# A change to a kernel

A Trainium2 kernel in raw Bass. Each change is traced through the code before it is run; then its result is given, and at the end why.

## The inputs

From the reference program:

~~~python
D_MODEL = 1024
BATCH = 1
SEQ = 2048
DEPTH = 1
N_MIXERS = 2
NORM_EPS = 1e-6
GLA_HEADS = 4
GLA_DK = D_MODEL // 2
GLA_DV = D_MODEL
GLA_DK_HEAD = GLA_DK // GLA_HEADS
GLA_DV_HEAD = GLA_DV // GLA_HEADS
GLA_RANK = 16
GLA_TAU = 16.0
GLA_CHUNK = 64
GLA_IN = 2 * GLA_DK + GLA_DV + GLA_RANK + GLA_DV
DSW_HEADS = 16
DSW_HEAD_DIM = D_MODEL // DSW_HEADS
DSW_WIDTH = DSW_HEADS * DSW_HEAD_DIM
DSW_GROUPS = ((128, 1), (512, 4), (2048, 16))
N_GROUPS = len(DSW_GROUPS)
DSW_IN = N_GROUPS * 3 * DSW_WIDTH + DSW_WIDTH
REL_BUCKETS = 32
REL_MAX_DIST = 2048
D_MIX = D_MODEL
M_HEADS = 4
M_DH = 96
M_W = M_HEADS * M_DH
M_CHUNK = 64
M_CONV = 4
A_HEADS = 6
A_KV = 2
A_DH = 64
A_W = A_HEADS * A_DH
A_KVW = A_KV * A_DH
WINDOW = 128
S_HEADS = 4
S_DH = 64
S_W = S_HEADS * S_DH
S_BLOCK = 128
EPS = 1e-6
SPLITS = (M_W, M_W, M_HEADS, M_HEADS, M_W,
          A_W, A_KVW, A_KVW, A_W,
          S_W, S_W, S_W, S_W)
N_IN = int(sum(SPLITS))
_drawn_inputs = setup_inputs
def setup_inputs(seed=0):
    out = dict(first_inputs(seed))
    for name, value in second_inputs(seed + 1).items():
        if name != "x":
            out[name + "_2"] = value
    return out
def setup_inputs(seed=0):
    import zlib
    import numpy as np
    out = dict(_drawn_inputs(seed))
    spreads = {}
    factors = {'g_post_2': 4.102,
     'm_conv_b_2': 6.072,
     'm_b_i_2': 64.0,
     'm_b_f_2': 24.224,
     'm_norm_g_2': 5.266,
     'm_skip_2': 8.0,
     'a_sinks_2': 25.303}
    for name, (base, spread) in spreads.items():
        noise = np.random.default_rng([zlib.crc32(name.encode()), seed]).standard_normal(out[name].shape)
        drawn = base * np.exp(spread * noise) if base else spread * noise
        out[name] = __import__('jax').numpy.asarray(drawn.astype(out[name].dtype))
    for name, factor in factors.items():
        out[name] = (out[name] * factor).astype(out[name].dtype)
    return out
~~~

## The kernel

This version passes the check below. Parts that the changes do not touch are left out, as marked.

~~~python
from contextlib import ExitStack
import concourse.bass as bass
from concourse import mybir
ALU = mybir.AluOpType
ACT = mybir.ActivationFunctionType
AX = mybir.AxisListType
F32 = mybir.dt.float32
BF16 = mybir.dt.bfloat16
U32 = mybir.dt.uint32
P = 128
S = 2048
D = 1024
T = 128
NT = S // T
# ... lines 15 to 21 left out
NC = T // CH
# ... lines 23 to 30 left out
    def done(self, ins):
        self.n += 1
        ins.then_inc(self.sem, 1)
        self.eng.wait_ge(self.sem, self.base + self.n)
# ... lines 35 to 44 left out
def gla_phase(nc, x, c, ada_w, ada_b, ada_b_cols, norm_g, w_in, w_alpha, b_alpha, norm_h, w_out, final_g, x1,
              w_all, h_hi, h_lo, mod, all_in, w_2, c_2_row, w_mod_t, b_mod_2, g_pre_2, w2_hi, w2_lo):
    with ExitStack() as ctx:
# ... lines 48 to 60 left out
        def carve(n):
            at = used[0]
# ... lines 63 to 67 left out
        qT, kT = carve(512), carve(512)
# ... lines 69 to 81 left out
        ident = sb("ident", [P, P])
# ... lines 83 to 101 left out
        banks = [ctx.enter_context(nc.psum_tensor(f"g_bank{b}", [P, 512], F32)) for b in range(8)]
        G0, G1, TR, A, O0, O1, KV0, KV1 = banks
# ... lines 104 to 121 left out
        def slot(j):
# ... lines 123 to 132 left out
        def _(sp):
            def wait(name, v):
                if not (isinstance(v, int) and v <= 0):
                    sp.wait_ge(s[name], v)
# ... lines 137 to 156 left out
            def load_piece(j):
                if j >= N_SIDE:
                    return
                if splits(j):
                    rows, cs = w2_piece(split_no(j))
                    sp.dma_start(slot(j), w_2[rows, cs]).then_inc(piece_in[j % 2], 16)
# ... lines 163 to 217 left out
        def _(pool):
            pool.memset(ones[:], 1.0).then_inc(s["pool_pre"], 1)
            pool.memset(ident[:], 0.0).then_inc(s["pool_pre"], 1)
# ... lines 221 to 235 left out
            def tile(i):
                pool.wait_ge(s["silu_arg"], i + 1)
                pool.tensor_tensor(r_sb.rearrange("p (h e) -> p h e", h=GH), r_sb.rearrange("p (h e) -> p h e", h=GH),
                                   nh_row[:].unsqueeze(1).broadcast_to([P, GH, GDV]), ALU.mult).then_inc(s["r_gained"], 1)
# ... lines 240 to 251 left out
        def _(act):
            def wait(name, v):
                if not (isinstance(v, int) and v <= 0):
                    act.wait_ge(s[name], v)
# ... lines 256 to 259 left out
            act.activation(c_t, c_col, ACT.Exp, scale=-1.0).then_inc(s["c_silu"], 1)
            def x_stats(i, par, half, link, squares=r_sb):
# ... lines 262 to 265 left out
                act.activation(rsx, lnx, ACT.Exp, scale=-0.5).then_inc(s["x_stat"], 1)
# ... lines 267 to 270 left out
            def y_tail(i, link):
# ... lines 272 to 275 left out
                act.activation(rsy, lny, ACT.Exp, scale=-0.5).then_inc(s["y_stat"], 1)
# ... lines 277 to 282 left out
            def piece_highs(jobs):
                for j in jobs:
                    if splits(j):
# ... lines 286 to 289 left out
                        act.activation(piece_hi[:, p % 2, :], slot(j), ACT.Copy).then_inc(s["piece_high"], 1)
            def c2_silu():
                e2 = piece[:, 0:D]
                act.wait_ge(s["c2_in"], 16)
                act.activation(e2, c2_row, ACT.Relu, bias=floor_col).then_inc(s["c2_link"], 1)
                act.wait_ge(s["c2_link"], 1)
                act.activation(e2, e2, ACT.Exp, scale=-1.0, bias=floor_col).then_inc(s["c2_link"], 1)
                act.wait_ge(s["c2_link"], 2)
                act.activation(e2, e2, ACT.Ln, bias=one_col).then_inc(s["c2_link"], 1)
                act.wait_ge(s["c2_link"], 3)
                act.activation(e2, e2, ACT.Exp, scale=-1.0).then_inc(s["c2_link"], 1)
            def tile(i, par, half, first=False, last=False):
# ... lines 302 to 307 left out
                act.activation(qT, G0[:], ACT.Copy).then_inc(s["q_copied"], 1)
# ... lines 309 to 311 left out
                act.activation(tmp, tmp, ACT.Ln, bias=one_col).then_inc(s["gate_act"], 1)
                act.wait_ge(s["k_done"], i + 1)
                act.activation(kT, G0[:], ACT.Copy).then_inc(s["k_copied"], 1)
# ... lines 315 to 318 left out
                act.activation(e_q, tmp, ACT.Exp, scale=1.0 / TAU).then_inc(s["exp_q_done"], 1)
                act.activation(e_k, tmp, ACT.Exp, scale=-1.0 / TAU).then_inc(s["exp_k_done"], 1)
                act.activation(e_l, e_l, ACT.Exp, scale=1.0 / TAU).then_inc(s["exp_l_done"], 1)
                wait("o_done", i)
                act.activation(e_b, lg, ACT.Exp, scale=1.0 / TAU).then_inc(s["exp_b_done"], 1)
# ... lines 324 to 335 left out
                act.activation(klT, TR[:], ACT.Copy).then_inc(s["klT_copied"], 1)
# ... lines 337 to 347 left out
                act.activation(sg, sg, ACT.Ln, bias=one_col).then_inc(s["silu_ln"], 1)
# ... lines 349 to 354 left out
                act.activation(rso, lno, ACT.Exp, scale=-0.5).then_inc(s["o_stat"], 1)
                act.wait_ge(s["silu_arg"], i + 1)
                act.activation(sg, sg, ACT.Exp).then_inc(s["silu_exp"], 1)
# ... lines 358 to 375 left out
        def _(dve):
            def wait(name, v):
                if not (isinstance(v, int) and v <= 0):
                    dve.wait_ge(s[name], v)
# ... lines 380 to 408 left out
            def pieces(jobs):
                for j in jobs:
# ... lines 411 to 414 left out
                    else:
# ... lines 416 to 418 left out
                        at = slot(j)[:, 0:512]
                        ins = dve.scalar_tensor_tensor(at, at, 1.0, c2_row[:, q % 2 * 512:(q % 2 + 1) * 512], ALU.mult, ALU.mult,
                                                       accum_out=mod_part[:, q:q + 1])
                    ins.then_inc(s["piece_done"], 1)
            def modulation_2():
# ... lines 424 to 426 left out
                dve.tensor_tensor(mod[:].unsqueeze(2), halves[:, :, 0:1], halves[:, :, 1:2], ALU.add).then_inc(s["mod_2_done"], 1)
                dve.wait_ge(s["mod_2_done"], 1)
                dve.tensor_tensor(mod[:], mod[:], b2_col, ALU.add).then_inc(s["mod_2_done"], 1)
# ... lines 430 to 432 left out
            def h_low(i):
                dve.wait_ge(s["h_hi_done"], i + 1)
                dve.wait_ge(s["hf_done"], 2 * (i + 1))
                dve.tensor_tensor(h_lo[:].rearrange("p k t -> p (k t)"), xn[:],
                                  h_hi[:].rearrange("p k t -> p (k t)"), ALU.subtract).then_inc(s["h_lo_done"], 1)
# ... lines 438 to 443 left out
            def y_add(i, par, between):
                wait("x1_out", 16 * i)
                for n, bank in enumerate((G1, TR)):
# ... lines 447 to 450 left out
                    dve.tensor_tensor(xo[:, half], xo[:, half], xs[:, par, half], ALU.add).then_inc(s["x2_done"], 1)
# ... lines 452 to 456 left out
            DVE_LINKS = 4
# ... lines 458 to 467 left out
            def tile(i, par, first=False, last=False):
# ... lines 469 to 471 left out
                dve.tensor_tensor(lg.rearrange("p (h t) -> p h t", h=GH), A[:].rearrange("p (h t) -> p h t", h=GH),
                                  bal_col.unsqueeze(2).broadcast_to([P, GH, T]), ALU.add).then_inc(s["gate_in"], 1)
# ... lines 474 to 491 left out
                dve.tensor_tensor(e_k, kT, e_k, ALU.mult).then_inc(s["scores_in"], 1)
                dve.wait_ge(s["exp_l_done"], i + 1)
                dve.tensor_tensor(e_l, kT, e_l, ALU.mult).then_inc(s["scores_in"], 1)
# ... lines 495 to 518 left out
                if not last:
                    dve.wait_ge(s["kv_done"], i + 1)
                    dve.wait_ge(s["eb_scaled"], i + 1)
                    old, new = st[par], st[1 - par]
# ... lines 523 to 526 left out
                    ins.then_inc(s["state_done"], 1)
                dve.wait_ge(s["silu_ln"], i + 1)
                dve.scalar_tensor_tensor(sg, r_sb, 0.0, sg, ALU.min, ALU.subtract).then_inc(s["silu_arg"], 1)
# ... lines 530 to 541 left out
            def low(kb):
                dve.wait_ge(s["w_hi"], kb + 1)
                dve.tensor_tensor(wi_lo[:, kb, :], stage[:, (KB + kb) % NS, :], wi_hi[:, kb, :],
                                  ALU.subtract).then_inc(s["w_lo"], 1)
# ... lines 546 to 574 left out
        def _(pe):
            def wait(name, v):
                if not (isinstance(v, int) and v <= 0):
                    pe.wait_ge(s[name], v)
# ... lines 579 to 586 left out
            def by_feature(out, c0, width, name):
                cs = slice(c0, c0 + width)
                mm3(out, [(wi_hi[:, kb, cs], wi_lo[:, kb, cs], h_hi[:, kb, :], h_lo[:, kb, :]) for kb in range(KB)], name)
# ... lines 590 to 637 left out
            def tile(i, par, first=False, last=False):
# ... lines 639 to 678 left out
                if not last:
                    pe.wait_ge(s["klT_copied"], i + 1)
                    wait("state_done", i)
# ... lines 682 to 684 left out
                    ins.then_inc(s["kv_done"], 1)
                wait("state_done", i)
# ... lines 687 to 703 left out
MH, MD = 4, 96
MW = MH * MD
# ... lines 706 to 708 left out
AH, AKV, AD = 6, 2, 64
AG = AH // AKV
AW = AH * AD
WINDOW = 128
SH, SD = 4, 64
SW = SH * SD
FROW = 32
PARTS = [("i", MH), ("pad", FROW - MH), ("f", MH), ("u", MW), ("mz", MW), ("aq", AW), ("ak", AKV * AD), ("mv", MW),
         ("av", AKV * AD), ("az", AW), ("sq", SW), ("sk", SW), ("sz", SW), ("sv", SW)]
C0 = {n: sum(w for _, w in PARTS[:k]) for k, (n, _) in enumerate(PARTS)}
# ... lines 719 to 730 left out
def mix_phase(nc, x1, w_all, h_hi, h_lo, mod, all_in, g_pre, conv_w, conv_b, wq, wk, b_i, b_f, norm_h, skip, sinks,
              ym_d, ya_d, sq_d, sk_d, sv_d, sz_d, gate_d):
    with ExitStack() as ctx:
# ... lines 734 to 739 left out
        def carve(n, dt=F32):
            at = used[0]
# ... lines 742 to 752 left out
        va, vw = carve3(MH, MD + 1), carve3(MH, MD + 1)
        qT, kT, k_tok = carve3(MH, T), carve3(MH, T), carve3(MH, MD)
        dx = carve3(MH, T)
        C_st = [carve3(MH, MD + 1) for _ in range(NC)]
# ... lines 757 to 759 left out
        aq = carve3(AG, T)
        ak, av = carve3(2, T), carve(AKV * AD)
        av_hl = carve(2 * 3 * AKV * AD, BF16).rearrange("p (v s n) -> p v s n", v=2, s=3)
        sc = carve3(AH, 2 * T)
# ... lines 764 to 771 left out
        bias = carve3(AH, 2 * T)
        maskneg = sb("maskneg", [P, T])
        ident, ones = sb("ident", [P, P]), sb("ones", [P, 1])
# ... lines 775 to 783 left out
        at = [0]
# ... lines 785 to 792 left out
        g_col, x_col, carry = col(MH), col(3 * MH), col(MH)
        w_col, s_col, n_col = x_col[:, 0:MH], x_col[:, MH:2 * MH], x_col[:, 2 * MH:3 * MH]
        dn, rd, ssh, lnh, rsh = col(MH), col(MH), col(MH), col(MH), col(MH)
        snk, mx, ngm, es, sm, rs_a = (col(AH) for _ in range(6))
        banks = [ctx.enter_context(nc.psum_tensor(f"m_bank{b}", [P, 512], F32)) for b in range(8)]
        G0, G1, TR, B3, B4, B5, B6, B7 = banks
        names = ("w_zeroed max_rows_done consts_in pool_pre consts_ready bias_ready scale_ready gate_out "
                 "x_stat xn_done xT_done hf_done h_hi_done h_lo_done "
                 "gates_done gates_read gate_abs u_done u_copied mz_done mz_read aqk_done aqk_copied tv_done tv_copied "
                 "cols_done neg_max_done cols_exp az_done az_read qk_done qk_copied ktok_turned ktok_copied sqk_done sqk_copied "
                 "qk_scores dx_arg dx_exp dx_done kv_done state_done sz_done sz_read inter_done intra_done "
# ... lines 804 to 810 stand in the diff
        SMALL = 8 + 2 * len(PIECES)
        block = ctx.enter_context(nc.Block())
        def by_head(bank):
# ... lines 814 to 819 stand in the diff
                    eng.wait_ge(s[name], v)
            return wait
        def all_tiles(tile):
# ... lines 823 to 825 left out
        def _(sp):
            wait = waiter(sp)
            small = [(cw_col, conv_w), (cb_col, conv_b), (bi_col[0:MH], b_i), (bf_col[0:MH], b_f), (gp_col, g_pre),
                     (hn_col, norm_h), (sk_col, skip), (snk, sinks.partition_broadcast(P))]
            for n, (h, b) in enumerate(PIECES):
                at, end = max(h * MD, b * P), min((h + 1) * MD, (b + 1) * P)
# ... lines 832 to 841 left out
            def store_ya(i):
                wait("ya_split", 2 * (i + 1))
                sp.dma_start(ya_d[bass.ds(i * P, P), :], ya_hl.rearrange("p s n -> p (s n)")).then_inc(s["ya_out"], 16)
            def tile(i, par, half, first, last):
# ... lines 846 to 854 left out
                for g in range(2):
                    ps = slice(g * SD, (g + 1) * SD)
                    for v in range(2):
                        dst = sq_d[bass.ds(i * SD, SD), :].rearrange("r (v b g t) -> r v b g t", v=2, b=2, g=2)
                        sp.dma_start(dst[:, v, :, g, :], sqk_hl[ps, v, 0:SW].rearrange("p (b t) -> p b t", b=2))\
                          .then_inc(s["sq_out"], 16)
                        dst = sk_d[bass.ds(i * P + v * SD, SD), :].rearrange("r (b g t) -> r b g t", b=2, g=2)
                        sp.dma_start(dst[:, :, g, :], sqk_hl[ps, v, SW:2 * SW].rearrange("p (b t) -> p b t", b=2))\
                          .then_inc(s["sk_out"], 16)
                if not first:
                    store_ya(i - 1)
                wait("sv_copied", i + 1)
                sp.dma_start(sv_d[bass.ds(i * P, P), :], sv).then_inc(s["sv_out"], 16)
# ... lines 868 to 875 stand in the diff
                sp.wait_ge(s[n], 64 * NT)
            sp.wait_ge(s["gate_out"], 16)
        @block.gpsimd
        def _(pool):
# ... lines 880 to 906 left out
            pool.memset(va[:, :, MD:MD + 1], 1.0).then_inc(s["consts_ready"], 1)
# ... lines 908 to 914 left out
            pool.affine_select(out=bias, in_=bias, compare_op=ALU.is_ge, fill=MASKED, base=-1,
                               pattern=[[0, AH], [1, 2 * T]], channel_multiplier=-1).then_inc(s["bias_ready"], 1)
# ... lines 917 to 924 left out
            def split_ym(i):
# ... lines 926 to 929 left out
                pool.tensor_tensor(ym_hl[:, 1], ym, ym_hl[:, 0], ALU.subtract).then_inc(s["ym_split"], 1)
            def split_ya(i):
                pool.wait_ge(s["ya_done"], i + 1)
                wait("ya_out", 16 * i)
                pool.tensor_tensor(ya_hl[:, 0], ya, ones[:].broadcast_to([P, AG * T]), ALU.mult).then_inc(s["ya_split"], 1)
                pool.wait_ge(s["ya_split"], 2 * i + 1)
                pool.tensor_tensor(ya_hl[:, 1], ya, ya_hl[:, 0], ALU.subtract).then_inc(s["ya_split"], 1)
            def tile(i, par, half, first, last):
# ... lines 938 to 949 left out
                pool.tensor_tensor(cv, cv, wide(cb_col), ALU.add).then_inc(s["conv_done"], 1)
# ... lines 951 to 954 left out
                pool.wait_ge(s["tv_copied"], i + 1)
                wait("av_done", i - 1)
                slot = i % 3
# ... lines 958 to 960 left out
                pool.tensor_tensor(av_hl[:, 1, slot, :], av, av_hl[:, 0, slot, :], ALU.subtract).then_inc(s["av_lo"], 1)
                if not first:
                    split_ya(i - 1)
# ... lines 964 to 966 left out
                pool.tensor_tensor(sqk_hl[:, 0], sqk, ones[:].broadcast_to([P, 2 * SW]), ALU.mult)\
                    .then_inc(s["sqk_split"], 1)
                pool.wait_ge(s["sqk_split"], 2 * i + 1)
                pool.tensor_tensor(sqk_hl[:, 1], sqk, sqk_hl[:, 0], ALU.subtract).then_inc(s["sqk_split"], 1)
# ... lines 971 to 978 stand in the diff
            act.preload_act_table_set("natural_log_exp_and_others")
            def x_stats(i, par, half, link):
                act.wait_ge(x_in[par], 16 * (half + par))
                wait("h_lo_done", i - 1)
                wait("h_hi_done", i - 1)
                link.done(act.activation(xn, xs[:, par, :], ACT.Square, accum_out=ssx))
                link.done(act.activation(lnx, ssx, ACT.Ln, scale=1.0 / D, bias=eps_col))
                act.activation(rsx, lnx, ACT.Exp, scale=-0.5).then_inc(s["x_stat"], 1)
# ... lines 987 to 990 left out
            def gate_out(name, bank, n, at, i, par):
                act.wait_ge(s[name + "_done"], i + 1)
                act.activation(z_sb[par][0:n, at[0]:at[1]], bank[0:n, 0:at[1] - at[0]], ACT.Copy)
                act.activation(e_sb[0:n, at[0]:at[1]], bank[0:n, 0:at[1] - at[0]], ACT.Relu, bias=floor_col)\
# ... lines 995 to 1007 stand in the diff
                wait("conv_done", i)
                act.activation(u_sb[:, :, TAPS - 1:], by_block(G0), ACT.Copy).then_inc(s["u_copied"], 1)
                act.wait_ge(s["gates_read"], i + 1)
                link.done(act.activation(ft, fr, ACT.Abs))
                link.done(act.activation(ft, ft, ACT.Exp, scale=-1.0))
                act.activation(ft, ft, ACT.Ln, bias=one_col[0:MH]).then_inc(s["gate_abs"], 1)
                wait("silu_done", i)
                wait("sz_out", 16 * (i - 1) if not first else 0)
                gate_out("mz", G1, P, (0, 384), i, par)
                act.wait_ge(s["aqk_done"], i + 1)
                wait("scores_done", i)
                act.activation(aq.rearrange("p j t -> p (j t)"), G0[:, 0:AG * T], ACT.Copy, scale=AD ** -0.5)
                act.activation(ak[:, par, :], G0[:, AG * T:AG * T + T], ACT.Copy).then_inc(s["aqk_copied"], 1)
# ... lines 1021 to 1027 left out
                act.activation(ec, ec, ACT.Exp, scale=-1.0).then_inc(s["conv_exp"], 1)
                act.wait_ge(s["tv_done"], i + 1)
                wait("av_lo", i)
                act.activation(va[:, :, 0:MD], G1[:, 0:MW].rearrange("p (h e) -> p h e", h=MH), ACT.Copy)
                act.activation(av, G1[:, MW:MW + AKV * AD], ACT.Copy).then_inc(s["tv_copied"], 1)
                if not last:
                    x_stats(i + 1, 1 - par, half + par, link)
                act.wait_ge(s["cols_done"], i + 1)
                wait("num_done", i)
                act.activation(g_col, TR[:, 0:MH], ACT.Copy)
                act.activation(x_col, TR[:, MH:4 * MH], ACT.Exp)
                act.activation(carry[0:MD], TR[0:MD, 4 * MH:5 * MH], ACT.Exp).then_inc(s["cols_exp"], 1)
# ... lines 1040 to 1045 stand in the diff
                act.wait_ge(s["sqk_done"], i + 1)
                wait("sqk_split", 2 * i)
                act.activation(sqk[:, 0:SW], G1[:, 0:SW], ACT.Copy, scale=SD ** -0.5).then_inc(s["sqk_copied"], 1)
                act.activation(sqk[:, SW:2 * SW], G1[:, SW:2 * SW], ACT.Copy).then_inc(s["sqk_copied"], 1)
                if not last:
                    h_high(i + 1)
                gate_out("sz", G0, P, (768, 1024), i, par)
                act.wait_ge(s["sz_read"], i + 1)
# ... lines 1054 to 1059 stand in the diff
                act.wait_ge(s["h_sq"], i + 1)
                for h in range(MH):
                    ins = act.activation(dx[:, h, 0:MD], hh[:, h, :], ACT.Square, accum_out=ssh[:, h:h + 1])
# ... lines 1063 to 1077 stand in the diff
            h_shift = mod[:, 0:8]
            def x_norm(i, par):
                dve.wait_ge(s["x_stat"], i)
                dve.tensor_scalar(xn, xs[:, par, :], rsx, None, ALU.mult).then_inc(s["xn_done"], 1)
            def h_make(i):
                for n, bank in enumerate((TR, B5)):
                    dve.wait_ge(s["xT_done"], 2 * (i - 1) + n + 1)
                    for m in range(4):
                        kb = 4 * n + m
                        ins = dve.tensor_scalar(xn[:, kb * T:(kb + 1) * T], bank[:, m * T:(m + 1) * T],
                                                h_scale[:, kb:kb + 1], h_shift[:, kb:kb + 1], ALU.mult, ALU.add)
                    ins.then_inc(s["hf_done"], 1)
            def h_low(i):
# ... lines 1091 to 1093 left out
                dve.tensor_tensor(h_los[i % 2][:].rearrange("p k t -> p (k t)"), xn,
                                  h_his[i % 2][:].rearrange("p k t -> p (k t)"), ALU.subtract).then_inc(s["h_lo_done"], 1)
            DVE_LINKS = 19
            def heads_out(i, par):
# ... lines 1098 to 1105 left out
                dve.wait_ge(s["silu_done"], i + 1)
                dve.tensor_tensor(ym, ym, z_sb[par][:, 0:384].rearrange("p (b t) -> p b t", b=MB),
                                  ALU.mult).then_inc(s["ym_done"], 1)
            def p_scale(i):
                dve.wait_ge(s["p_done"], i + 1)
                dve.tensor_tensor(sm, sm, es, ALU.add).then_inc(s["p_link"], 1)
                dve.wait_ge(s["p_link"], 2 * i + 1)
                dve.reciprocal(rs_a, sm).then_inc(s["p_link"], 1)
                dve.wait_ge(s["p_link"], 2 * i + 2)
                k0 = T if i == 0 else 0
# ... lines 1116 to 1122 stand in the diff
                    dve.tensor_tensor(lo, bank[:].rearrange("p (h k t) -> p h k t", h=2, k=2)[:, :, k0:2], hi, ALU.subtract)\
# ... lines 1124 to 1131 stand in the diff
                dve.tensor_scalar(li, TR[0:MH, 0:T], bi_col[0:MH], None, ALU.add)
                dve.tensor_scalar(fr, TR[FROW:FROW + MH, 0:T], bf_col[0:MH], None, ALU.add).then_inc(s["gates_read"], 1)
                if not first:
                    p_scale(i - 1)
# ... lines 1136 to 1138 left out
                link.done(dve.scalar_tensor_tensor(fr, fr, 0.0, ft, ALU.min, ALU.subtract))
                link.done(dve.tensor_tensor_scan(b_r, keep[:], fr, 0.0, ALU.mult, ALU.add))
                link.done(dve.tensor_tensor(g_r, li, b_r, ALU.subtract))
# ... lines 1142 to 1147 left out
                dve.scalar_tensor_tensor(nm_r, b_r, -1.0, m_r, ALU.mult, ALU.subtract).then_inc(s["rows_done"], 1)
# ... lines 1149 to 1151 left out
                dve.tensor_tensor(nm3[2 * FROW:2 * FROW + MH], nM_r, nm3[FROW:FROW + MH], ALU.subtract).then_inc(s["max_rows_done"], 1)
# ... lines 1153 to 1159 left out
                dve.wait_ge(s["cols_exp"], i + 1)
                dve.wait_ge(s["neg_max_done"], i + 1)
                wait("h_done", i)
                for h in range(MH):
                    ins = dve.scalar_tensor_tensor(dx[:, h, :], B7[:, h * T:(h + 1) * T], g_col[:, h:h + 1],
                                                   maskneg[:], ALU.add, ALU.min)
# ... lines 1166 to 1197 stand in the diff
                link.done(dve.scalar_tensor_tensor(dn, den, -1.0, den, ALU.mult, ALU.max))
                dve.tensor_tensor(dn, dn, n_col, ALU.max).then_inc(s["num_done"], 1)
                dve.wait_ge(s["num_done"], i + 1)
# ... lines 1201 to 1232 stand in the diff
            def mm3(out, parts, name):
                n = len(parts)
                for k, (l_hi, l_lo, r_hi, r_lo) in enumerate(parts):
                    pe.matmul(out, l_hi, r_hi, start=(k == 0), stop=False)
# ... lines 1237 to 1240 left out
            def by_feature(i, bank, blocks, name):
                h_h, h_l = h_his[i % 2], h_los[i % 2]
                for n, (c0, width) in enumerate(blocks):
                    cs = slice(c0, c0 + width)
                    mm3(bank[0:width, n * T:(n + 1) * T],
                        [(w_hi[:, kb, cs], w_lo[:, kb, cs], h_h[:, kb, :], h_l[:, kb, :]) for kb in range(KB)],
                        name if n == len(blocks) - 1 else None)
# ... lines 1248 to 1253 left out
            def arrived(n):
                pe.wait_ge(all_in[n], 32)
            def turn_x(i, n):
                pe.wait_ge(s["xn_done"], i)
                if n == 0:
                    wait("cols_exp", i)
                else:
                    wait("ktok_copied", i)
                for m in range(4):
                    kb = 4 * n + m
                    ins = pe.transpose((TR, B5)[n][:, m * T:(m + 1) * T], xn[:, kb * P:(kb + 1) * P], ident[:])
# ... lines 1265 to 1271 stand in the diff
                            continue
                        ins = pe.transpose(bank[:, k * T:(k + 1) * T], sc[:, head, half * T:(half + 1) * T], ident[:])
                    ins.then_inc(s["pT_done"], 1)
            def p_times_v(i, first):
                pe.wait_ge(s["p_lo"], 3 * (i + 1))
                pe.wait_ge(s["av_lo"], i + 1)
                pT = pT_hl.rearrange("p v (g j k) t -> p v g j k t", g=AKV, k=2)
                terms = [(half, v, p) for half in range(1 if first else 0, 2) for v, p in ((0, 0), (0, 1), (1, 0))]
                for n, (half, v, p) in enumerate(terms):
                    slot = (i if half else i - 1) % 3
                    for g in range(AKV):
                        gs = slice(g * AD, (g + 1) * AD)
                        ins = pe.matmul(B6[gs, 0:AG * T].rearrange("p (j t) -> p j t", j=AG), av_hl[:, v, slot, gs],
                                        pT[:, p, g, :, half, :], start=(n == 0), stop=(n == len(terms) - 1),
                                        skip_group_check=True)
                ins.then_inc(s["av_done"], 1)
            def turn_h(i):
                pe.wait_ge(s["h_hdone"], i + 1)
                flat = hh.rearrange("p h e -> p (h e)")
# ... lines 1291 to 1296 stand in the diff
                    arrived(0)
                cs = slice(C0["i"], C0["i"] + FROW + MH)
                mm3(TR[0:FROW + MH, 0:T], [(w_hi[:, kb, cs], w_lo[:, kb, cs], h_his[i % 2][:, kb, :], h_los[i % 2][:, kb, :])
                                           for kb in range(KB)], "gates_done")
                wait("sz_read", i)
                by_feature(i, G0, [(C0["u"] + b * P, P) for b in range(MB)], "u_done")
                wait("sv_copied", i)
                if first:
                    arrived(1)
                by_feature(i, G1, [(C0["mz"] + b * P, P) for b in range(MB)], "mz_done")
# ... lines 1307 to 1319 left out
                for n, row in enumerate((g_r, wi_r, ws_r, nm_r)):
                    ins = pe.transpose(TR[:, n * MH:(n + 1) * MH], row, ident[0:MH, 0:MH])
                ins.then_inc(s["cols_done"], 1)
                pe.wait_ge(s["aqk_copied"], i + 1)
                if first:
                    arrived(4)
                by_feature(i, G0, [(C0["az"] + n * P, P) for n in range(AG)], "az_done")
                wait("ym_mid", i)
                pe.wait_ge(s["max_rows_done"], i + 1)
                for h in range(MH):
                    ins = pe.matmul(B7[:, h * T:(h + 1) * T], sel[:, h, :], nm3[:], start=True, stop=True)
# ... lines 1331 to 1336 stand in the diff
                for n, (h, b) in enumerate(PIECES):
                    hs = slice(h * T, (h + 1) * T)
                    first_b, last_b = (h, b - 1) not in PIECES, (h, b + 1) not in PIECES
# ... lines 1340 to 1403 stand in the diff
UNITS = 4
def stick_phase(nc, x1, g_post, w2_hi, w2_lo, gate_d, ym_d, ya_d, sq_d, sk_d, sv_d, sz_d, out):
    with ExitStack() as ctx:
# ... lines 1407 to 1435 left out
        banks = [ctx.enter_context(nc.psum_tensor(f"s_bank{b}", [P, 512], F32)) for b in range(8)]
# ... lines 1437 to 1447 left out
            def wait(name, v):
                if v > 0:
                    eng.wait_ge(s[name], v)
# ... lines 1451 to 1468 left out
        at = 0
# ... lines 1470 to 1552 left out
        def _(pool):
# ... lines 1554 to 1577 left out
            for step in range(STEPS + 6):
                g, k = step - SOFT, (step - SOFT) % UNITS
                if 0 <= g < NU:
                    pool.wait_ge(s["sp_done"], g + 1)
                    wait("cs_done", g - NH + 3)
                    pool.tensor_tensor(hi[g % NH][:], sp_[k], one_col.broadcast_to([P, 512]), ALU.mult).then_inc(s["hi_done"], 1)
# ... lines 1584 to 1588 left out
        def _(act):
# ... lines 1590 to 1592 left out
            def z_abs_exp_ln(g):
# ... lines 1594 to 1602 left out
                act.activation(ab[k], ab[k], ACT.Exp, scale=-1.0).then_inc(s["abs_exp"], 1)
                act.wait_ge(s["abs_exp"], g + 1)
                act.activation(ab[k], ab[k], ACT.Ln, bias=one_col).then_inc(s["ln_done"], 1)
            def weight(g):
                k = g % UNITS
                act.wait_ge(s["arg_done"], g + 1)
                act.activation(ar[k][:], ar[k][:], ACT.Exp).then_inc(s["a_done"], 1)
# ... lines 1610 to 1620 left out
            def y_square(n, k):
                act.wait_ge(s["y_read"], UNITS * n + k + 1)
                act.activation(junk[:], y_sb[:, k, :], ACT.Square, accum_out=ssy[:, k:k + 1]).then_inc(s["y_sq"], 1)
# ... lines 1624 to 1629 left out
                else:
# ... lines 1631 to 1635 left out
                    act.activation(rsy[:, tt:tt + 1], lny[:, tt:tt + 1], ACT.Exp, scale=-0.5).then_inc(s["y_stat"], 1)
# ... lines 1637 to 1657 left out
        def _(dve):
# ... lines 1659 to 1675 left out
            def softplus(g):
# ... lines 1677 to 1680 left out
                dve.scalar_tensor_tensor(sp_[k], zs[g % NH][:], 0.0, ab[k], ALU.max, ALU.add).then_inc(s["sp_done"], 1)
            def low(g):
                dve.wait_ge(s["hi_done"], g + 1)
                dve.tensor_tensor(lo[g % NH][:], sp_[g % UNITS], hi[g % NH][:], ALU.subtract).then_inc(s["lo_done"], 1)
            def exponent(g):
# ... lines 1686 to 1688 left out
                dve.tensor_tensor(ar[k][:], zs[g % NH][:], C[k % 2][:], ALU.subtract).then_inc(s["arg_done"], 1)
# ... lines 1690 to 1696 left out
            def ys_low(n):
                side = n % SIDES
                dve.wait_ge(s["ys_hi_done"], n + 1)
                dve.tensor_tensor(ys_lo[side][:].rearrange("p b t -> p (b t)"), ys,
                                  ys_hi[side][:].rearrange("p b t -> p (b t)"), ALU.subtract).then_inc(s["ys_lo_done"], 1)
            def y_whole(k):
# ... lines 1703 to 1705 left out
                dve.tensor_tensor(y_sb[:, k, :], M[k % 2][:], y_part[:, k, :], ALU.add).then_inc(s["y_read"], 1)
            def y_scale(n, tt, halves=(0, 1)):
                dve.wait_ge(s["row_done"], 1)
                dve.wait_ge(s["y_stat"], 2 * n + tt + 1)
                for h in halves:
# ... lines 1711 to 1714 left out
                    if n == LAST:
                        dve.wait_ge(s["x_in"], 32 * (n + 1))
                        dve.wait_ge(s["y_scaled"], 4 * n + 2 * tt + h + 1)
                        dve.tensor_tensor(xr[n % 2][:, tt, half], xr[n % 2][:, tt, half], yt, ALU.add).then_inc(s["y_last"], 1)
# ... lines 1719 to 1876 left out
def _w_in_2_columns():
# ... lines 1878 to 1880 left out
    at, lies = 0, {}
# ... lines 1882 to 1917 left out
~~~

## The check

Each version is built for the chip and then run in the instruction-level simulator with its race detector on. The run must end, and the outputs must be finite and agree with the reference within bounds. A version can fail by a data race, a semaphore race, a deadlock, NaN or inf, wrong values, a read of memory that it has not written, or a refusal by the build. The simulator fills memory that was never written with NaN and refuses most reads of bytes that still belong to an earlier tile.

## Change 1, to the kernel above

~~~diff
--- before.py
+++ after.py
@@ -804,7 +804,7 @@
                  "sv_done sv_copied conv_done conv_link conv_exp cu_done skc_done vw_done num_done h_sq h_done hT_done ym_mid ym_done ym_split "
                  "scores_done h_hdone max_done p_done p_scaled pT_done p_hi p_lo av_hi av_lo av_done ya_done ya_split "
                  "rows_done silu_rec silu_done p_link sqk_split ym_out ya_out sq_out sk_out sv_out sz_out dve_pre act_pre dve_link act_link "
-                 "head_2_scored").split()
+                 "head_2_scored last_scores_added").split()
         sem = phase_semaphores(nc, ctx, "m_")
         s = {n: sem(n) for n in names}
         x_in = [sem(f"x_in{n}") for n in range(2)]
@@ -814,6 +814,8 @@
             return bank[0:MD, :].rearrange("p (h t) -> p h t", h=MH)
         def by_block(bank):
             return bank[:, 0:MB * T].rearrange("p (b t) -> p b t", b=MB)
+        def turned_banks(i):
+            return (B3, B4, B5) if i < NT - 1 else (B3, TR, B5)
         def waiter(eng):
             def wait(name, v):
                 if not (isinstance(v, int) and v <= 0):
@@ -868,8 +870,8 @@
                 wait("silu_done", i + 1)
                 sp.dma_start(sz_d[bass.ds(i * P, P), :], z_sb[par][:, 768:1024]).then_inc(s["sz_out"], 16)
             all_tiles(tile)
+            store_ya(NT - 1)
             store_ym(NT - 1)
-            store_ya(NT - 1)
             for n in ("ym_out", "ya_out", "sv_out", "sz_out"):
                 sp.wait_ge(s[n], 16 * NT)
             for n in ("sq_out", "sk_out"):
@@ -971,8 +973,8 @@
                 pool.wait_ge(s["silu_rec"], i + 1)
                 pool.tensor_tensor(z_sb[par], z_sb[par], e_sb, ALU.mult).then_inc(s["silu_done"], 1)
             all_tiles(tile)
+            split_ya(NT - 1)
             split_ym(NT - 1)
-            split_ya(NT - 1)
         @block.scalar
         def _(act):
             wait = waiter(act)
@@ -995,13 +997,20 @@
                    .then_inc(s[name + "_read"], 1)
             ACT_LINKS = 11
             def p_high(i):
-                for n, bank in enumerate((B3, B4, B5)):
+                for n, bank in enumerate(turned_banks(i)):
                     act.wait_ge(s["pT_done"], 3 * i + n + 1)
                     wait("av_done", i)
                     k0 = 1 if i == 0 else 0
                     act.activation(pT_hl[:, 0, 4 * n:4 * n + 4, :].rearrange("p (h k) t -> p h k t", k=2)[:, :, k0:2],
                                    bank[:].rearrange("p (h k t) -> p h k t", h=2, k=2)[:, :, k0:2], ACT.Copy)\
                        .then_inc(s["p_hi"], 1)
+            def weights(i, first):
+                act.wait_ge(s["max_done"], i + 1)
+                act.activation(es, es, ACT.Exp)
+                for n in range(AH):
+                    at = sc[:, n, T if first else 0:2 * T]
+                    ins = act.activation(at, at, ACT.Exp, bias=ngm[:, n:n + 1], accum_out=sm[:, n:n + 1])
+                ins.then_inc(s["p_done"], 1)
             def tile(i, par, half, first, last):
                 link = Link(act, s["act_link"], ACT_LINKS * i)
                 act.wait_ge(s["u_done"], i + 1)
@@ -1040,6 +1049,8 @@
                 act.wait_ge(s["dx_arg"], i + 1)
                 act.activation(dx, dx, ACT.Exp).then_inc(s["dx_exp"], 1)
                 gate_out("az", G0, P, (384, 768), i, par)
+                if last:
+                    weights(i, first)
                 act.wait_ge(s["qk_done"], i + 1)
                 act.activation(qT[0:MD], by_head(B3), ACT.Copy, scale=MD ** -0.5)
                 act.activation(kT[0:MD], by_head(B4), ACT.Copy).then_inc(s["qk_copied"], 1)
@@ -1054,6 +1065,8 @@
                 link.done(act.activation(e_sb, e_sb, ACT.Exp, scale=-1.0, bias=floor_col))
                 link.done(act.activation(e_sb, e_sb, ACT.Ln, bias=one_col))
                 act.activation(e_sb, e_sb, ACT.Exp, scale=-1.0).then_inc(s["silu_rec"], 1)
+                if last:
+                    p_high(i)
                 act.wait_ge(s["sv_done"], i + 1)
                 wait("sv_out", 16 * i)
                 act.activation(sv, G1[:, 0:SW], ACT.Copy).then_inc(s["sv_copied"], 1)
@@ -1063,15 +1076,10 @@
                 link.done(ins)
                 link.done(act.activation(lnh, ssh, ACT.Ln, scale=1.0 / MD, bias=eps_col))
                 act.activation(rsh, lnh, ACT.Exp, scale=-0.5).then_inc(s["h_done"], 1)
-                act.wait_ge(s["max_done"], i + 1)
-                act.activation(es, es, ACT.Exp)
-                for n in range(AH):
-                    at = sc[:, n, T if first else 0:2 * T]
-                    ins = act.activation(at, at, ACT.Exp, bias=ngm[:, n:n + 1], accum_out=sm[:, n:n + 1])
-                ins.then_inc(s["p_done"], 1)
+                if not last:
+                    weights(i, first)
             act.wait_ge(s["consts_ready"], 1)
             all_tiles(tile)
-            p_high(NT - 1)
         @block.vector
         def _(dve):
             wait = waiter(dve)
@@ -1116,7 +1124,7 @@
                 dve.tensor_tensor(sc[:, :, k0:2 * T], sc[:, :, k0:2 * T], rs_a.unsqueeze(2).broadcast_to([P, AH, 2 * T - k0]),
                                   ALU.mult).then_inc(s["p_scaled"], 1)
             def p_low(i):
-                for n, bank in enumerate((B3, B4, B5)):
+                for n, bank in enumerate(turned_banks(i)):
                     dve.wait_ge(s["p_hi"], 3 * i + n + 1)
                     k0 = 1 if i == 0 else 0
                     hi, lo = (pT_hl[:, v, 4 * n:4 * n + 4, :].rearrange("p (h k) t -> p h k t", k=2)[:, :, k0:2] for v in range(2))
@@ -1124,8 +1132,27 @@
                        .then_inc(s["p_lo"], 1)
             def window_out(i, par):
                 dve.wait_ge(s["av_done"], i + 1)
+                dve.wait_ge(s["silu_done"], i + 1)
                 wait("ya_split", 2 * i)
                 dve.tensor_tensor(ya, B6[:, 0:AG * T], z_sb[par][:, 384:768], ALU.mult).then_inc(s["ya_done"], 1)
+            def row_maxima(i, first, link):
+                k0 = T if first else 0
+                if first:
+                    dve.wait_ge(s["bias_ready"], 1)
+                for n, bank in enumerate((B3, B5, B6)):
+                    dve.wait_ge(s["scores_done"], i + 1)
+                    ins = dve.tensor_tensor(sc[:, 2 * n:2 * n + 2, k0:2 * T],
+                                            bank[:].rearrange("p (h s) -> p h s", h=2)[:, :, k0:2 * T],
+                                            bias[:, 2 * n:2 * n + 2, k0:2 * T], ALU.add)
+                if i == NT - 1:
+                    ins.then_inc(s["last_scores_added"], 1)
+                    dve.wait_ge(s["last_scores_added"], 1)
+                else:
+                    link.done(ins)
+                link.done(dve.tensor_reduce(mx, sc[:, :, k0:2 * T], AX.X, ALU.max))
+                link.done(dve.tensor_tensor(mx, mx, snk, ALU.max))
+                link.done(dve.tensor_tensor(es, snk, mx, ALU.subtract))
+                dve.tensor_scalar(ngm, mx, -1.0, None, ALU.mult).then_inc(s["max_done"], 1)
             def tile(i, par, half, first, last):
                 link = Link(dve, s["dve_link"], DVE_LINKS * i)
                 dve.wait_ge(s["gates_done"], i + 1)
@@ -1166,32 +1193,36 @@
                 ins.then_inc(s["dx_arg"], 1)
                 if not first:
                     window_out(i - 1, 1 - par)
-                dve.wait_ge(s["tv_copied"], i + 1)
-                wait("kv_done", i)
-                dve.tensor_tensor(vw, va, s_col.unsqueeze(2).broadcast_to([P, MH, MD + 1]), ALU.mult)\
-                   .then_inc(s["vw_done"], 1)
                 if not last:
+                    dve.wait_ge(s["tv_copied"], i + 1)
+                    wait("kv_done", i)
+                    dve.tensor_tensor(vw, va, s_col.unsqueeze(2).broadcast_to([P, MH, MD + 1]), ALU.mult)\
+                       .then_inc(s["vw_done"], 1)
                     x_norm(i + 1, 1 - par)
-                dve.wait_ge(s["ktok_turned"], i + 1)
-                dve.tensor_copy(k_tok, B5[:, 0:MW].rearrange("p (h e) -> p h e", h=MH)).then_inc(s["ktok_copied"], 1)
+                    dve.wait_ge(s["ktok_turned"], i + 1)
+                    dve.tensor_copy(k_tok, B5[:, 0:MW].rearrange("p (h e) -> p h e", h=MH)).then_inc(s["ktok_copied"], 1)
+                else:
+                    row_maxima(i, first, link)
+                    p_scale(i)
                 dve.wait_ge(s["dx_exp"], i + 1)
                 dve.wait_ge(s["qk_scores"], i + 1)
                 dve.tensor_tensor(dx, B6[:].rearrange("p (h t) -> p h t", h=MH), dx, ALU.mult)\
                    .then_inc(s["dx_done"], 1)
                 if not last:
                     h_make(i + 1)
-                dve.wait_ge(s["kv_done"], i + 1)
-                old, new = C_st[par], C_st[1 - par]
-                for h in range(MH):
-                    ins = dve.scalar_tensor_tensor(new[0:MD, h, :], old[0:MD, h, :], carry[0:MD, h:h + 1],
-                                                   B3[0:MD, h * (MD + 1):(h + 1) * (MD + 1)], ALU.mult, ALU.add)
-                ins.then_inc(s["state_done"], 1)
-                if not last:
+                    dve.wait_ge(s["kv_done"], i + 1)
+                    old, new = C_st[par], C_st[1 - par]
+                    for h in range(MH):
+                        ins = dve.scalar_tensor_tensor(new[0:MD, h, :], old[0:MD, h, :], carry[0:MD, h:h + 1],
+                                                       B3[0:MD, h * (MD + 1):(h + 1) * (MD + 1)], ALU.mult, ALU.add)
+                    ins.then_inc(s["state_done"], 1)
                     h_low(i + 1)
                 dve.wait_ge(s["inter_done"], i + 1)
                 wait("hT_done", i)
                 link.done(dve.tensor_tensor(nb, B4[:, 0:MH * (MD + 1)].rearrange("p (h e) -> p h e", h=MH),
                                             w_col.unsqueeze(2).broadcast_to([P, MH, MD + 1]), ALU.mult))
+                if last:
+                    p_low(i)
                 dve.wait_ge(s["intra_done"], i + 1)
                 link.done(dve.tensor_tensor(nb, nb, B7[:, 0:MH * (MD + 1)].rearrange("p (h e) -> p h e", h=MH), ALU.add))
                 den = nb[:, :, MD:MD + 1].rearrange("p h o -> p (h o)")
@@ -1201,32 +1232,20 @@
                 link.done(dve.reciprocal(rd, dn))
                 dve.tensor_tensor(hh, nb[:, :, 0:MD], rd.unsqueeze(2).broadcast_to([P, MH, MD]), ALU.mult)\
                    .then_inc(s["h_sq"], 1)
-                k0 = T if first else 0
-                if first:
-                    dve.wait_ge(s["bias_ready"], 1)
-                for n, bank in enumerate((B3, B5, B6)):
-                    dve.wait_ge(s["scores_done"], i + 1)
-                    ins = dve.tensor_tensor(sc[:, 2 * n:2 * n + 2, k0:2 * T],
-                                            bank[:].rearrange("p (h s) -> p h s", h=2)[:, :, k0:2 * T],
-                                            bias[:, 2 * n:2 * n + 2, k0:2 * T], ALU.add)
-                link.done(ins)
-                link.done(dve.tensor_reduce(mx, sc[:, :, k0:2 * T], AX.X, ALU.max))
-                link.done(dve.tensor_tensor(mx, mx, snk, ALU.max))
-                link.done(dve.tensor_tensor(es, snk, mx, ALU.subtract))
-                dve.tensor_scalar(ngm, mx, -1.0, None, ALU.mult).then_inc(s["max_done"], 1)
+                if not last:
+                    row_maxima(i, first, link)
+                else:
+                    window_out(i, par)
                 dve.wait_ge(s["h_done"], i + 1)
                 dve.tensor_tensor(hh, hh, rsh.unsqueeze(2).broadcast_to([P, MH, MD]), ALU.mult)\
                    .then_inc(s["h_hdone"], 1)
-                assert link.n == DVE_LINKS, link.n
+                assert link.n == DVE_LINKS - last, link.n
             dve.wait_ge(s["consts_ready"], 1)
             dve.wait_ge(s["consts_in"], 16 * SMALL)
             dve.scalar_tensor_tensor(h_scale, mod[:, 8:16], 1.0, gp_col, ALU.add, ALU.mult).then_inc(s["scale_ready"], 1)
             dve.wait_ge(s["scale_ready"], 1)
             all_tiles(tile)
-            p_scale(NT - 1)
             heads_out(NT - 1, 1)
-            p_low(NT - 1)
-            window_out(NT - 1, 1)
         @block.tensor
         def _(pe):
             wait = waiter(pe)
@@ -1265,7 +1284,7 @@
                 ins.then_inc(s["xT_done"], 1)
             def turn_p(i, first):
                 pe.wait_ge(s["p_scaled"], i + 1)
-                for n, bank in enumerate((B3, B4, B5)):
+                for n, bank in enumerate(turned_banks(i)):
                     for k in range(4):
                         head, half = 2 * n + k // 2, k % 2
                         if first and half == 0:
@@ -1291,6 +1310,20 @@
                 for b in range(MB):
                     ins = pe.transpose(B7[:, b * T:(b + 1) * T], flat[:, b * P:(b + 1) * P], ident[:])
                 ins.then_inc(s["hT_done"], 1)
+            def window_scores(i, par, first):
+                for head in (0, 1, 2, 4, 5, 3):
+                    if head == 3:
+                        pe.wait_ge(s["head_2_scored"], i + 1)
+                    for half in range(1 if first else 0, 2):
+                        slot = par if half else 1 - par
+                        g, j = head // AG, head % AG
+                        ps = slice(g * AD, (g + 1) * AD)
+                        at = (head % 2) * 2 * T + half * T
+                        ins = pe.matmul((B3, B5, B6)[head // 2][:, at:at + T], aq[ps, j, :], ak[ps, slot, :],
+                                        start=True, stop=True)
+                    if head == 2:
+                        ins.then_inc(s["head_2_scored"], 1)
+                ins.then_inc(s["scores_done"], 1)
             def tile(i, par, half, first, last):
                 wait("h_lo_done", i)
                 if first:
@@ -1331,6 +1364,12 @@
                 ins.then_inc(s["neg_max_done"], 1)
                 if not first:
                     p_times_v(i - 1, i == 1)
+                if last:
+                    wait("ya_done", i)
+                    window_scores(i, par, first)
+                    pe.wait_ge(s["tv_copied"], i + 1)
+                    by_feature(i, G1, [(C0["sq"] + n * P, P) for n in range(4)], "sqk_done")
+                    pe.wait_ge(s["last_scores_added"], 1)
                 pe.wait_ge(s["cu_done"], i + 1)
                 if first:
                     pe.wait_ge(s["consts_in"], 16 * SMALL)
@@ -1340,64 +1379,59 @@
                     pe.matmul(B3[0:MD, hs], wq_sb[:, n, :], cu[:, b, :], start=first_b, stop=last_b)
                     ins = pe.matmul(B4[0:MD, hs], wk_sb[:, n, :], cu[:, b, :], start=first_b, stop=last_b)
                 ins.then_inc(s["qk_done"], 1)
-                pe.wait_ge(s["tv_copied"], i + 1)
-                if first:
-                    arrived(5)
-                by_feature(i, G1, [(C0["sq"] + n * P, P) for n in range(4)], "sqk_done")
-                pe.wait_ge(s["qk_copied"], i + 1)
-                for h in range(MH):
-                    ins = pe.transpose(B5[:, h * MD:(h + 1) * MD], kT[0:MD, h, :], ident[0:MD, 0:MD])
-                ins.then_inc(s["ktok_turned"], 1)
+                if not last:
+                    pe.wait_ge(s["tv_copied"], i + 1)
+                    if first:
+                        arrived(5)
+                    by_feature(i, G1, [(C0["sq"] + n * P, P) for n in range(4)], "sqk_done")
+                    pe.wait_ge(s["qk_copied"], i + 1)
+                    for h in range(MH):
+                        ins = pe.transpose(B5[:, h * MD:(h + 1) * MD], kT[0:MD, h, :], ident[0:MD, 0:MD])
+                    ins.then_inc(s["ktok_turned"], 1)
+                else:
+                    pe.wait_ge(s["az_read"], i + 1)
+                    by_feature(i, G0, [(C0["sz"] + n * P, P) for n in range(2)], "sz_done")
+                    pe.wait_ge(s["qk_copied"], i + 1)
                 wait("ya_done", i)
                 for h in range(MH):
                     ins = pe.matmul(B6[:, h * T:(h + 1) * T], kT[0:MD, h, :], qT[0:MD, h, :], start=True, stop=True)
                 ins.then_inc(s["qk_scores"], 1)
                 if not last:
                     turn_x(i + 1, 0)
-                pe.wait_ge(s["ktok_copied"], i + 1)
-                pe.wait_ge(s["vw_done"], i + 1)
-                for h in range(MH):
-                    ins = pe.matmul(B3[0:MD, h * (MD + 1):(h + 1) * (MD + 1)], k_tok[:, h, :], vw[:, h, :],
-                                    start=True, stop=True)
-                ins.then_inc(s["kv_done"], 1)
-                if not last:
+                    pe.wait_ge(s["ktok_copied"], i + 1)
+                    pe.wait_ge(s["vw_done"], i + 1)
+                    for h in range(MH):
+                        ins = pe.matmul(B3[0:MD, h * (MD + 1):(h + 1) * (MD + 1)], k_tok[:, h, :], vw[:, h, :],
+                                        start=True, stop=True)
+                    ins.then_inc(s["kv_done"], 1)
                     turn_x(i + 1, 1)
-                pe.wait_ge(s["az_read"], i + 1)
-                if first:
-                    arrived(6)
-                by_feature(i, G0, [(C0["sz"] + n * P, P) for n in range(2)], "sz_done")
+                    pe.wait_ge(s["az_read"], i + 1)
+                    if first:
+                        arrived(6)
+                    by_feature(i, G0, [(C0["sz"] + n * P, P) for n in range(2)], "sz_done")
                 wait("state_done", i)
                 for h in range(MH):
                     ins = pe.matmul(B4[:, h * (MD + 1):(h + 1) * (MD + 1)], qT[0:MD, h, :], C_st[par][0:MD, h, :],
                                     start=True, stop=True)
                 ins.then_inc(s["inter_done"], 1)
                 pe.wait_ge(s["sqk_copied"], 2 * (i + 1))
+                if last:
+                    pe.wait_ge(s["cols_exp"], i + 1)
+                    turn_p(i, first)
                 by_token(i, G1, C0["sv"], SW, "sv_done")
                 pe.wait_ge(s["dx_done"], i + 1)
+                if last:
+                    p_times_v(i, first)
                 for h in range(MH):
                     ins = pe.matmul(B7[:, h * (MD + 1):(h + 1) * (MD + 1)], dx[:, h, :], va[:, h, :],
                                     start=True, stop=True)
                 ins.then_inc(s["intra_done"], 1)
-                pe.wait_ge(s["state_done"], i + 1)
                 if not last:
+                    pe.wait_ge(s["state_done"], i + 1)
                     pe.wait_ge(s["hf_done"], 2 * (i + 1))
-                for head in (0, 1, 2, 4, 5, 3):
-                    if head == 3:
-                        pe.wait_ge(s["head_2_scored"], i + 1)
-                    for half in range(1 if first else 0, 2):
-                        slot = par if half else 1 - par
-                        g, j = head // AG, head % AG
-                        ps = slice(g * AD, (g + 1) * AD)
-                        at = (head % 2) * 2 * T + half * T
-                        ins = pe.matmul((B3, B5, B6)[head // 2][:, at:at + T], aq[ps, j, :], ak[ps, slot, :],
-                                        start=True, stop=True)
-                    if head == 2:
-                        ins.then_inc(s["head_2_scored"], 1)
-                ins.then_inc(s["scores_done"], 1)
+                    window_scores(i, par, first)
             all_tiles(tile)
-            turn_p(NT - 1, False)
             turn_h(NT - 1)
-            p_times_v(NT - 1, False)
 NY = (MW + AW + SW) // P
 T2 = 2 * T
 NP2 = S // T2
~~~

### Trace

1. The hunks in order.
 - Names: adds `last_scores_added`.
 - `turned_banks(i)`: TR replaces B4 for i = 15.
 - SP and Pool tails: ya goes before ym.
 - ACT: `p_high` uses `turned_banks`; `weights` is factored out. On the last tile it runs after `gate_out("az")`, and `p_high(15)` runs after `silu_rec`. The tail call goes.
 - DVE: `p_low` uses `turned_banks`; `window_out` also waits `silu_done`; `row_maxima` is factored out. The last tile drops vw, k_tok and the state update, moves `row_maxima` earlier and `p_scale`, `p_low` and `window_out` inside, and its link count is 18.
 - PE: `turn_p` uses `turned_banks`; `window_scores` is factored out. On the last tile the scores, sq/sk, sz, `turn_p` and `p_times_v` move; kv and ktok go.

2. Is `i < NT - 1` legal, that is, is i a Python number? `h_his[i % 2]`, `z_sb[par]` and `k0 = T if i == 0 else 0` use it in Python. `p_times_v(i - 1, i == 1)` separates i = 1 from the others, so the tiles are distinguished at build time. Trip 0 gives (B3,B4,B5), trip 7 the same, trip 15 (B3,TR,B5). All three users call with the same i for one set of weights: 14 during tile 15, then 15. The banks agree.

3. Link count. `row_maxima` has four `link.done` calls: adds, reduce, max, subtract. For i = 15 the first becomes `last_scores_added`, leaving three, so one fewer than 19. `DVE_LINKS - last` is 18. The base is 19·15 and nothing follows it, so no later wait expects the missing increment.

4. Do waits on removed increments remain? vw_done, ktok_turned, ktok_copied, kv_done and state_done stop at 15. Removed with them in tile 15 are PE's `ktok_copied`, `vw_done` and `state_done` i+1, and DVE's `tv_copied`, `ktok_turned` and `kv_done` i+1. What remains is `wait("state_done", i)` with 15, which tile 14 supplies. `turn_x` is not called. No printed line asks for 16.

5. Deadlock trace, tile 15, first half. PE passes neg_max_done 16 and `p_times_v(14)` (p_lo 45), giving av_done 15, then waits ya_done 15. DVE, after dx_arg, runs `window_out(14)`: av_done 15, silu_done 15 from Pool tile 14, ya_split 28. It gives ya_done 15, so PE scores, scores_done 16. DVE `row_maxima` adds, gives last_scores_added 1, then max_done 16. ACT has done cols_exp, dx exp and az (az_done precedes neg_max on PE), and sits in `weights`; it gives p_done 16. DVE `p_scale(15)` waits p_done 16, then p_link 31 and 32, and gives p_scaled 16. No wait points backward here.

6. Second half. PE computed sq/sk after tv_copied 16, passes last_scores_added, cu_done, and gives qk_done 16. ACT then copies q and k (qk_copied), sqk, and reads sz. PE's sz needs only az_read 16, given before `weights`. PE qk_scores 16 lets DVE make dx_done 16. PE inter needs state_done 15; DVE forms nb, then blocks in `p_low(15)` for p_hi 46. ACT reaches silu_rec, then `p_high(15)` waits pT_done 46. PE `turn_p(15)` needs sqk_copied 32, cols_exp 16 and p_scaled 16, all given. So p_hi 46..48, then p_lo 48. PE's sv needs nothing from DVE; `p_times_v(15)` gets p_lo 48, then intra. DVE waits intra_done only after `p_low`. ACT waits sv_done only after `p_high`. The ring does not close.

7. End. DVE h_sq, then `window_out(15)`: av_done 16 came before intra; silu_done 16 comes from Pool after silu_rec; ya_split 30 comes from Pool's `split_ya(14)`, before its silu work. ACT's h_done needs h_sq, already given. Pool then takes ya_done 16 before ym, and SP takes ya first likewise. DVE gives ya before `heads_out(15)`, matching that order.

8. Banks: could a new PE write overtake a reader? Scores into B3/B5: tile 14's turned weights were read by ACT then DVE, and p_lo 45 covers both. Scores into B6: ya_done 15 follows its read. q/k projection into B3 and B4: DVE's read of B3 is closed by `last_scores_added`; its increment rides on the third add, and DVE is a strict FIFO by the Trainium skill's PSUM page. B4's last readers precede p_lo 45. qk into B6: the same semaphore.
 `turn_p` into B3: ACT's q copy is closed by qk_copied 16. Into TR: ACT's `g_col`, `x_col` and `carry` reads are closed by `cols_exp` 16, and DVE's gate reads precede the column transposes' data. Into B5: last_scores_added. B4 still holds inter for nb, which is why TR matters; it is untouched. `p_times_v(15)` into B6: dx_done 16. Intra into B7: DVE read it at dx_arg, before dx_done.

9. Row tiles. The Trainium skill says TensorE writes from different row tiles must not share a bank at once. Heads 0–2 use partitions 0–63 and 3–5 use 64–127. Only B5 is shared, by heads 2 and 3, and `head_2_scored` 16 stands before head 3. Its new successors in B3, B5 and B6 all follow the last_scores_added wait.

10. SBUF. sc: PE's transposes of tile 14 finished before p_lo 45, hence before scores_done 16 lets DVE overwrite. ACT exponentiates after max_done, DVE scales after p_done, PE reads after p_scaled. es, sm, ngm: DVE's `p_scale(14)` precedes on its own queue with p_link waits; ACT's old ngm read ended before p_done 15. pT_hl: ACT waits av_done 15, and `p_low` follows through p_hi. aq/ak: PE waited aqk_copied 16. av_hl slots for i = 15 are 0 and 2, with av_lo 16 waited. ya: ya_split 30. z_sb[1]: the new silu_done wait, now needed because the read is no longer after `heads_out`, holds.

11. Values and legality. The final state is unused, so the dropped update loses nothing. Operand shapes and engines are unchanged; TR is a [128,512] fp32 bank like B4. The added SBUF is nil. The semaphore total rests on left-out lines, growth one.

12. Forecast. No step leaves an unordered access or cycle. The riskiest access is the early q/k projection over B3 while DVE may still read scores; `pe.wait_ge(s["last_scores_added"], 1)` closes it. The remaining risk is in left-out lines, such as aliased carved buffers. A pass is expected.

Verdict before the run: it passes the check (chance of passing: 88 in 100).

### Result

The version passed the check. It also gave the right result on a Trainium2 chip.

## Why change 1 passed

A near version failed with a data race:

~~~text
RaceCondition: Single-core race (core 0)
READ(m_arena) without proper synchronization with prior op WRITE(m_arena) which is Pool instruction #397, but this READ is only synchronized with Pool instructions through #394.
Prior Instruction I-11684 :  PL TensorTensor wait:S[m_silu_rec]>=16 out=[dt.float32@m_arena_set+2560:[[23800, 128], [1, 1024]]] in=[dt.float32@m_arena_set+2560:[[23800, 128], [1, 1024]], dt.float32@m_arena_set+3584:[[23800, 128], [1, 1024]]] op=AluOpType.mult  update:S[m_silu_done]++1
[cut]
~~~

From that version to this one:

~~~diff
--- before.py
+++ after.py
@@ -1133,4 +1133,5 @@
             def window_out(i, par):
                 dve.wait_ge(s["av_done"], i + 1)
+                dve.wait_ge(s["silu_done"], i + 1)
                 wait("ya_split", 2 * i)
                 dve.tensor_tensor(ya, B6[:, 0:AG * T], z_sb[par][:, 384:768], ALU.mult).then_inc(s["ya_done"], 1)
~~~

The place where the near version breaks is DVE's gate read in `window_out(15)`. Pool rewrites all of `z_sb[1]` in `pool.tensor_tensor(z_sb[par], z_sb[par], e_sb, ALU.mult)`, and `window_out` reads its columns 384:768. Before this change `window_out(NT - 1, 1)` followed `heads_out(NT - 1, 1)` on DVE, whose `dve.wait_ge(s["silu_done"], i + 1)` ordered the read. Now it runs inside tile 15, ahead of that call.

The other waits on that path do not cover Pool's multiply. `av_done` 16 comes from PE. `ya_split` 30 comes from `split_ya(14)`, which Pool issues before its silu multiply. ACT's `p_high(15)` follows `silu_rec`, the multiply's input, not its end. The new `dve.wait_ge(s["silu_done"], i + 1)` asks for 16 and orders the pair.

The near version lacks only that line. Its message names Pool #397, waiting `S[m_silu_rec]>=16` and updating `m_silu_done`, so tile 15's multiply, over 1024 elements at offset 2560. The READ was synchronized only through Pool #394. The message is cut before the reader. The printed reads of that tile's product in `heads_out` and in SP's `sz_d` store have their own `silu_done` waits, and the one line that differs stands in `window_out`, which leaves the `window_out(15)` multiply. The rule, that a read must be synchronized with another engine's prior write, comes from the message.

The rest holds too: `last_scores_added` guards B3, B5 and B6, and TR spares B4, where DVE still reads the inter product.

The trace in hindsight. Step 10 decided it: it names the new `silu_done` wait and says why it became necessary once the read left its place after `heads_out`. Step 7 gives the order that makes `ya_split` 30 insufficient. Step 12 ranked the early q/k projection as riskiest; the near run shows the gate read was a place that really breaks. 

The doubts about the link count of 18, the wait ring of steps 5 and 6, and aliased carved buffers are settled for the simulator by the pass; the chip run separately gave right values. Steps 11 and 12 left the semaphore total and the carving to left-out lines, and the build and run accepted both.

To carry over. When a call is moved ahead of another on the same engine, list the waits that the overtaken call performed and check that the moved one performs each it relied on; a wait on the operation that feeds a writer does not cover the writer.
